# A change to a kernel

A Trainium2 kernel in Tile for eight cores. Each change is traced through the code before it is run; then its result is given, and at the end why.

## The inputs

From the reference program:

~~~python
D_MODEL = 1024
BATCH = 1
SEQ = 1024
DEPTH = 1
EPS = 1e-5
D_SSD = D_MODEL
SSD_HEAD_DIM = 64
SSD_HEADS = D_SSD // SSD_HEAD_DIM
SSD_GROUPS = 2
SSD_HEADS_PER_GROUP = SSD_HEADS // SSD_GROUPS
SSD_STATE = 128
CONV_WIDTH = 4
CHUNK = 128
D_XBC = D_SSD + 2 * SSD_GROUPS * SSD_STATE
D_ATTN = D_MODEL
ATTN_HEADS = 8
ATTN_QK_DIM = 64
ATTN_V_DIM = D_ATTN // ATTN_HEADS
D_QK = ATTN_HEADS * 2 * ATTN_QK_DIM
Q_BLOCK = 128
D_MIX = D_SSD + D_ATTN
SPLITS = [D_SSD,
          D_SSD + D_XBC,
          D_SSD + D_XBC + SSD_HEADS,
          D_SSD + D_XBC + SSD_HEADS + D_QK,
          D_SSD + D_XBC + SSD_HEADS + 2 * D_QK,
          D_SSD + D_XBC + SSD_HEADS + 2 * D_QK + D_ATTN]
D_IN_PROJ = SPLITS[-1] + D_ATTN
kernel_name = 'hybrid_ssd_diffattn_block'
_drawn_inputs = setup_float32
def setup_float32(seed: int = 0) -> dict:
    key = jax.random.key(0)
    ks = jax.random.split(key, 18)
    f32 = jnp.float32
    x = jax.random.normal(ks[0], (BATCH, SEQ, D_MODEL), f32)
    norm_gain = 1.0 + 0.02 * jax.random.normal(ks[1], (DEPTH, D_MODEL), f32)
    w_in = jax.random.normal(ks[2], (DEPTH, D_MODEL, D_IN_PROJ), f32) * D_MODEL ** -0.5
    conv_w = jax.random.normal(ks[3], (DEPTH, CONV_WIDTH, D_XBC), f32) * CONV_WIDTH ** -0.5
    conv_b = 0.02 * jax.random.normal(ks[4], (DEPTH, D_XBC), f32)
    u = jax.random.uniform(ks[5], (DEPTH, SSD_HEADS), f32)
    dt0 = jnp.exp(u * (math.log(0.1) - math.log(0.001)) + math.log(0.001))
    dt_bias = dt0 + jnp.log(-jnp.expm1(-dt0))
    a_log = jnp.log(jax.random.uniform(ks[6], (DEPTH, SSD_HEADS), f32, 1.0, 16.0))
    d_skip = 1.0 + 0.1 * jax.random.normal(ks[7], (DEPTH, SSD_HEADS), f32)
    ssd_norm_gain = 1.0 + 0.02 * jax.random.normal(ks[8], (DEPTH, D_SSD), f32)
    lambda_q1 = 0.1 * jax.random.normal(ks[9], (DEPTH, ATTN_QK_DIM), f32)
    lambda_k1 = 0.1 * jax.random.normal(ks[10], (DEPTH, ATTN_QK_DIM), f32)
    lambda_q2 = 0.1 * jax.random.normal(ks[11], (DEPTH, ATTN_QK_DIM), f32)
    lambda_k2 = 0.1 * jax.random.normal(ks[12], (DEPTH, ATTN_QK_DIM), f32)
    subln_gain = 1.0 + 0.02 * jax.random.normal(ks[13], (DEPTH, ATTN_V_DIM), f32)
    w_out = jax.random.normal(ks[14], (DEPTH, D_MIX, D_MODEL), f32) * D_MIX ** -0.5
    final_norm_gain = 1.0 + 0.02 * jax.random.normal(ks[15], (D_MODEL,), f32)
    return {'x': x, 'norm_gain': norm_gain, 'w_in': w_in, 'conv_w': conv_w,
            'conv_b': conv_b, 'dt_bias': dt_bias, 'a_log': a_log, 'd_skip': d_skip,
            'ssd_norm_gain': ssd_norm_gain, 'lambda_q1': lambda_q1,
            'lambda_k1': lambda_k1, 'lambda_q2': lambda_q2, 'lambda_k2': lambda_k2,
            'subln_gain': subln_gain, 'w_out': w_out, 'final_norm_gain': final_norm_gain}
def setup_float32(seed=0):
    import zlib
    import numpy as np
    out = dict(_drawn_inputs(seed))
    spreads = {}
    factors = {'conv_b': 3.783,
     'ssd_norm_gain': 21.381,
     'lambda_q1': 35.295,
     'lambda_k1': 51.372,
     'lambda_k2': 29.048,
     'subln_gain': 39.536,
     'final_norm_gain': 8.181,
     'lambda_q2': 8.0}
    for name, (base, spread) in spreads.items():
        noise = np.random.default_rng([zlib.crc32(name.encode()), seed]).standard_normal(out[name].shape)
        drawn = base * np.exp(spread * noise) if base else spread * noise
        out[name] = __import__('jax').numpy.asarray(drawn.astype(out[name].dtype))
    for name, factor in factors.items():
        out[name] = (out[name] * factor).astype(out[name].dtype)
    return out
def setup_inputs():
    return {k: jnp.asarray(v).astype(jnp.bfloat16) for k, v in setup_float32(0).items()}
~~~

## The kernel

This version passes the check below. Parts that the changes do not touch are left out, as marked.

~~~python
import ml_dtypes
import numpy as np
import concourse.bass as bass
from concourse import mybir
F32 = mybir.dt.float32
BF16 = mybir.dt.bfloat16
ALU = mybir.AluOpType
ACTF = mybir.ActivationFunctionType
PE = mybir.EngineType.PE
DVE = mybir.EngineType.DVE
ACT = mybir.EngineType.Activation
POOL = mybir.EngineType.Pool
NOSYNC = mybir.DependencyInfo(mybir.DependencyClass.NoSync, mybir.DependencyReason.DATA)
SYNC = mybir.DependencyInfo(mybir.DependencyClass.Sync, mybir.DependencyReason.DATA)
SHARD8 = ("core_a", "core_b", "hbm")
EPS = 1e-5
LAMBDA_INIT = 0.2
P = 128
HALF = 512
NEG = -1.0e30
OSC = 2.0 ** -8
OMAX = 1.6e18
OOVF = 3.4028235e38 * OSC * OSC
def input_shard_spec():
    return {
        "dt_bias": (None, SHARD8),
        "a_log": (None, SHARD8),
        "d_skip": (None, SHARD8),
    }
ORDER = """
d d d d d d a2 a2 d d a0 a0 d d a2 d d d a3 a0 a2 t a3 d a0 d d a0 d d a3 a1 d a0 a0 a1 a1 a2 d a1 d
a0 a2 s0 d a7 a3 a7 a3 d a0 s0 d a4 a4 a1 d a4 s0 s0 s0 a4 d s0 a3 s0 a0 a2 s0 a5 d s0 a3 a5 a5 s0 d
d d a3 s0 a4 a5 a1 s0 a1 d a4 d a4 a0 a1 a5 s0 a6 d a5 d a1 a2 a3 a0 a6 a0 s1 a2 a6 s1 a1 a4 a4 s0
a5 a4 a6 a4 d a5 a3 s0 s0 s1 a4 a1 a2 d s1 s1 a5 a6 a6 a5 s0 a4 a7 a5 a2 a1 d a2 a1 a3 s1 p0 s1 a6
o0 a2 s1 a3 o0 a7 a3 d s1 s1 a4 s1 a5 s1 o0 a6 a4 s1 o0 a6 s1 a5 a7 o0 a5 a4 s1 a7 a4 a5 f0 a6 a5 a7
a6 f0 s1 a5 a7 f0 s1 f0 a6 p1 a6 a7 o1 a7 a7 o1 a6 o1 o1 a6 a7 f1 a7 o1 a7 a6 o2 a6 f1 a7 o2 a7 f1
a7 o2 f1 o2 f2 o2 f2 f2 f2
"""
WARM = (11, 4, 6)
def _tables():
    i = np.arange(P)
    ident = np.eye(P, dtype=np.float32)
    triu = (i[:, None] <= i[None, :]).astype(np.float32)
    pat64 = (i[:, None] % 64 == i[None, :] % 64).astype(np.float32) / 1024.0
    pat32 = (i[:, None] % 32 == i[None, :] % 32).astype(np.float32) / 1024.0
    small = np.concatenate([ident, triu], axis=1).astype(ml_dtypes.bfloat16)
    pats = np.concatenate([pat64, pat32], axis=1)
    bias = (8.0 * 2.0 ** -(np.arange(8) + 1.0)).astype(np.float32)[:, None]
    mask = np.ones((8, 6), np.float32)
    mask[0, 0:3] = 0.0
    return small, pats, bias, mask
def kernel(tc, ins, outs):
# ... lines 53 to 57 left out
    pats_t = nc.inline_tensor(pats_np, name="tbl_pats")
    bias_t = nc.inline_tensor(bias_np, name="tbl_bias")
    mask_t = nc.inline_tensor(mask_np, name="tbl_mask")
    pid = nc.partition_id()
    from contextlib import ExitStack
    with ExitStack() as es:
        const = es.enter_context(tc.sbuf_pool(name="const", bufs=1))
        work = es.enter_context(tc.sbuf_pool(name="work", bufs=2))
        psA = es.enter_context(tc.psum_pool(name="psA", bufs=2))
        psD = es.enter_context(tc.psum_pool(name="psD", bufs=2))
        psS = es.enter_context(tc.psum_pool(name="psS", bufs=2))
        psW = es.enter_context(tc.psum_pool(name="psW", bufs=2))
        es.enter_context(tc.manual_schedule(engines={PE, DVE, ACT, POOL, mybir.EngineType.SP}))
        def act(out_, in_, func, **kw):
            return nc.scalar.activation(out_, in_, func, **kw)
        def gated(inst, after):
            tc.add_manual_dep(inst.ins, after.ins.name, SYNC, reason="bandwidth order")
            return inst
        def chain(prev, cur):
            return cur
        def bc(ap, shape):
            return ap.to_broadcast(shape)
        def silu_tanh(out_, z, t):
            nc.vector.scalar_tensor_tensor(out_, t, 1.0, z, ALU.add, ALU.mult)
        wsec = {}
        def wtile(name, n):
            t = const.tile([P, 8, n], BF16, name=f"w_{name}")
            wsec[name] = t
            return t
        def wload(eng, dst, off, k0=0, k1=8):
            return eng.dma_start(out=dst, in_=w_in[0, k0 * P:k1 * P, off].rearrange("(k p) n -> p k n", p=P))
        w_bc = wtile("bc", 512)
        w4 = const.tile([P, 4, 8, 128], BF16, name="w4")
        w_q, w_k, w_xs, w_zs = (w4[:, i, :, :] for i in range(4))
        wn = wtile("n", 258)
        kT = [const.tile([P, HALF], BF16, name=f"kT{i}") for i in range(2)]
        vN = [const.tile([P, 4, P], BF16, name=f"vN{i}") for i in range(2)]
        snd_bc = const.tile([P, 8, 2, 2, 64], BF16, name="snd_bc")
        rcv_bc = const.tile([P, 2, 2, 8, 64], BF16, name="rcv_bc")
        rcv_s = [const.tile([P, 8, 64], BF16, name=f"rcv_s{i}") for i in range(2)]
        snd_s = [const.tile([P, 8, 64], BF16, name=f"snd_s{i}") for i in range(2)]
        PIECES = [(0, 64), (512, 32), (768, 32)]
        snd_a = [const.tile([P, 8, n], BF16, name=f"snd_a{i}") for i, (_, n) in enumerate(PIECES)]
        rcv_a = [const.tile([P, 8, n], BF16, name=f"rcv_a{i}") for i, (_, n) in enumerate(PIECES)]
        snd_o = [const.tile([P, n * 8], BF16, name=f"snd_o{i}") for i, (_, n) in enumerate(PIECES)]
        rcv_o = [w_bc] + [w4[:, 2 * i:2 * i + 2, :, :].rearrange("p a k n -> p (a k n)").rearrange("p (r f) -> p r f", r=8) for i in range(2)]
        st = const.tile([P, 2, P], F32, name="st")
        stb = const.tile([P, 9, P], BF16, name="stb")
        xT = [const.tile([P, 8, 8, 64], BF16, name=f"xT{i}") for i in range(2)]
        xsR = [const.tile([P, 3 + HALF], BF16, name=f"xsR{i}") for i in range(2)]
        D = [dict() for _ in range(2)]
        shared = [t[:] for t in xT + [rcv_bc] + rcv_s + rcv_a + rcv_o[:1]] + rcv_o[1:]
        cc = es.enter_context(tc.collective(replica_groups=[list(range(8))], shared_outs=shared, sems=11))
        sem_i = [0]
        def exchange(dst, src, **kw):
            s = cc.sems[sem_i[0]]
            sem_i[0] += 1
            inc = cc.remote_dma_broadcast_einops(dst, src, remote_sem=s, **kw)
            return lambda: cc.wait_inc(s, inc, acquire=[dst])
        xo = const.tile([P, 1024], BF16, name="xo")
        xh = const.tile([P, 1024], BF16, name="xh")
        ngrow = const.tile([8, P], BF16, name="ngrow")
        grow = const.tile([9, P], BF16, name="grow")
        cwr = const.tile([4, 640], BF16, name="cwr")
        hmask = const.tile([P, 1], F32, name="hmask")
        small = const.tile([P, 256], BF16, name="small")
        patsT = const.tile([P, 256], F32, name="patsT")
        dtb = const.tile([P, 2], BF16, name="dtb")
        alog = const.tile([P, 2], BF16, name="alog")
        dsk = const.tile([P, 1], BF16, name="dsk")
        cb_row = const.tile([P, 5, 128], BF16, name="cb_row")
        conv_w, conv_b = ins["conv_w"], ins["conv_b"]
        ident, triu = small[:, 0:128], small[:, 128:256]
        ones = const.tile([P, 1], BF16, name="ones")
        mhalf = const.tile([P, 8], F32, name="mhalf")
        nc.vector.memset(mhalf[:], -0.5)
        warm = const.tile([P, 1], F32, name="warm")
        act(warm[:], mhalf[:, 0:1], ACTF.Tanh)
        wo = const.tile([P, 16, 1024], BF16, name="wo")
        nc.vector.memset(wo[:, 2, 0:512], 0.0)
        nc.vector.memset(cb_row[:], 0.0)
        nc.vector.memset(ones[:], 1.0)
        def warm_pe(n):
            pw = psW.tile([P, 512], F32, name="pw")
            for _ in range(n):
                nc.tensor.matmul(pw[:], wo[:, 2, 0:128], wo[:, 2, 0:512], start=True, stop=True)
        warm_pe(WARM[0])
        nc.sync.dma_start(out=xo[0:64, :], in_=x[0, bass.ds(pid * 64, 64), :])
        nc.scalar.dma_start(out=xo[64:128, :], in_=x[0, bass.ds(pid * 64 + HALF, 64), :])
        nc.sync.dma_start(out=small[:], in_=small_t[:, :])
        wload(nc.sync, w_bc[:, 0:2, :], slice(2048, 2560), 0, 2)
        nc.scalar.dma_start(out=cwr[:, 128:640], in_=conv_w[0, :, 1024:1536])
        nc.scalar.dma_start(out=ngrow[:], in_=ins["norm_gain"][0, :].rearrange("(k p) -> k p", p=P))
        nc.scalar.dma_start(out=cb_row[0:1, 1:5, :].rearrange("o b p -> o (b p)"), in_=conv_b[0:1, 1024:1536])
        nc.gpsimd.dma_start(out=xh[0:3, :], in_=x[0, bass.ds((pid * 64 + 1021) % 1024, 3), :])
        nc.gpsimd.dma_start(out=xh[3:6, :], in_=x[0, bass.ds(pid * 64 + 509, 3), :])
        nc.gpsimd.dma_start(out=hmask[0:6, :], in_=mask_t[bass.ds(pid, 1), :].rearrange("a p -> p a"))
        slope = const.tile([P, 1], F32, name="slope")
        nc.gpsimd.dma_start(out=slope[:], in_=bias_t[bass.ds(pid, 1), 0].partition_broadcast(P))
        nc.gpsimd.dma_start(out=cwr[:, 0:128], in_=conv_w[0, :, bass.ds(pid * 128, 128)])
        for k0 in (2, 4, 6):
            wload(nc.sync, w_bc[:, k0:k0 + 2, :], slice(2048, 2560), k0, k0 + 2)
        wload(nc.sync, w_q, bass.ds(pid * 128 + 2576, 128))
        lamv = const.tile([P, 4, 64], BF16, name="lamv")
        pats = {64: patsT[:, 0:128], 32: patsT[:, 128:256]}
        cols = const.tile([P, 52], F32, name="cols")
        diag = const.tile([P, 5, 4, P], BF16, name="diag")
        def build_diag(blocks):
            for b in blocks:
                for t in range(4):
                    c = 32 + 4 * b + t
                    if t % 2:
                        act(diag[:, b, t, :], ident, ACTF.Copy, scale=cols[:, c:c + 1])
                    else:
                        nc.vector.tensor_scalar(diag[:, b, t, :], ident, cols[:, c:c + 1], None, ALU.mult)
        dtbf = const.tile([P, 2], F32, name="dtbf")
        dskf = const.tile([P, 1], F32, name="dskf")
        aneg = const.tile([P, 2], F32, name="aneg")
        lprod = const.tile([P, 2, 64], F32, name="lprod")
        lsum = const.tile([P, 2], F32, name="lsum")
        lneg = const.tile([P, 1], F32, name="lneg")
        lexp = const.tile([P, 2], F32, name="lexp")
        sgh = const.tile([P, 8], F32, name="sgh")
        ag4 = const.tile([P, 1], F32, name="ag4")
        def small_consts():
            nc.vector.tensor_copy(dtbf[:], dtb[:])
            nc.vector.tensor_copy(dskf[:], dsk[:])
            act(aneg[:], alog[:], ACTF.Exp)
            nc.vector.tensor_scalar(aneg[:], aneg[:], -1.0, None, ALU.mult)
            for i in range(2):
                nc.vector.tensor_tensor_reduce(lprod[:, i, :], lamv[:, 2 * i, :], lamv[:, 2 * i + 1, :], 1.0, 0.0, ALU.mult, ALU.add, lsum[:, i:i + 1])
            act(lexp[:], lsum[:], ACTF.Exp)
            nc.vector.scalar_tensor_tensor(lneg[:], lexp[:, 1:2], -LAMBDA_INIT, lexp[:, 0:1], ALU.add, ALU.subtract)
            nc.vector.tensor_scalar(lneg[:], lneg[:], OSC, None, ALU.mult)
            nc.vector.tensor_scalar(sgh[:], cols[:, 8:16], 0.5, None, ALU.mult)
            nc.vector.tensor_scalar(ag4[:], cols[:, 16:17], 0.5 * (1.0 - LAMBDA_INIT), None, ALU.mult)
        ss = work.tile([P, 2], F32, name="ss")
        junk = wo[:, 0, :]
        act(junk[:, 0:512], xo[:, 0:512], ACTF.Square, accum_out=ss[:, 0:1])
        nc.vector.tensor_tensor_reduce(junk[:, 512:1024], xo[:, 512:1024], xo[:, 512:1024], 1.0, 1024 * EPS, ALU.mult, ALU.add, ss[:, 1:2])
        ms = work.tile([P, 1], F32, name="ms")
        nc.vector.tensor_scalar(ms[:], ss[:, 0:1], ss[:, 1:2], 1.0 / 1024, ALU.add, ALU.mult)
        rs = work.tile([P, 1], F32, name="rs")
        nc.gpsimd.tensor_tensor(rs[:], ms[:], mhalf[:, 0:1], ALU.pow)
        hss_ = work.tile([P, 1], F32, name="hss_")
# ... lines 203 to 208 left out
        prow = psD.tile([P, 24], BF16, name="pd")
# ... lines 210 to 215 left out
        rdg = const.tile([P, P], BF16, name="rdg")
        nc.vector.tensor_scalar(rdg[:], ident, rs[:], None, ALU.mult)
        xoT = const.tile([P, 8, 2, 67], BF16, name="xoT")
        ng_b = cols[:, 0:8].unsqueeze(2)
        pts = []
        for h in range(2):
            hs = slice(h * 64, (h + 1) * 64)
            pt = psA.tile([P, 8, 64], F32, name="ps")
# ... lines 224 to 227 left out
        hms = work.tile([P, 1], F32, name="ms")
        nc.vector.tensor_scalar(hms[0:6, :], hss_[0:6, :], 1.0 / 1024, EPS, ALU.mult, ALU.add)
        hrs = work.tile([P, 1], F32, name="rs")
        nc.gpsimd.tensor_tensor(hrs[0:6, :], hms[0:6, :], mhalf[0:6, 0:1], ALU.pow)
        gate0 = nc.vector.tensor_tensor(xoT[:, :, 0, 3:67], pts[0][:], bc(ng_b, [P, 8, 64]), ALU.mult)
        wait_x0 = None
        wait_x0 = exchange(xT[0][:], xoT[:, :, 0, 3:67], repeat="R p k t -> S p k R t")
        nc.vector.tensor_tensor(xoT[:, :, 1, 3:67], pts[1][:], bc(ng_b, [P, 8, 64]), ALU.mult)
        hdg = const.tile([6, 6], BF16, name="hdg")
        nc.vector.tensor_scalar(hdg[:], ident[0:6, 0:6], hrs[0:6, :], hmask[0:6, :], ALU.mult, ALU.mult)
        ph = psA.tile([P, 8, 2, 3], F32, name="ps")
# ... lines 239 to 242 left out
        build_diag((1, 2, 3, 4))
        nc.gpsimd.dma_start(out=cb_row[0:1, 0, :], in_=conv_b[0:1, bass.ds(pid * 128, 128)])
        nc.gpsimd.dma_start(out=grow[0:8, :], in_=ins["ssd_norm_gain"][0, :].rearrange("(k p) -> k p", p=P))
        nc.gpsimd.dma_start(out=grow[8:9, :], in_=ins["subln_gain"][0:1, :])
# ... lines 247 to 249 left out
        biasT = const.tile([P, 1024], F32, name="biasT")
        nc.gpsimd.iota(biasT[:], [[1, 1024]], base=-896, channel_multiplier=-1, allow_small_or_imprecise_dtypes=True)
        nc.gpsimd.tensor_scalar(biasT[:], biasT[:], slope[:], 1.0, ALU.mult, ALU.mult)
        nc.gpsimd.affine_select(biasT[:], biasT[:], [[-1, 1024]], ALU.is_ge, NEG, base=896, channel_multiplier=1)
        gated(wload(nc.sync, w_k, bass.ds(pid * 128 + 3600, 128)), gate0)
        wload(nc.sync, wn[:, :, 256:258], bass.ds(pid * 2 + 2560, 2))
        wload(nc.sync, wn[:, :, 0:128], bass.ds(pid * 128 + 4624, 128))
        wload(nc.sync, wn[:, :, 128:256], bass.ds(pid * 128 + 5648, 128))
        for i, nm in enumerate(("lambda_q1", "lambda_k1", "lambda_q2", "lambda_k2")):
            nc.sync.dma_start(out=lamv[:, i, :], in_=ins[nm][0, :].partition_broadcast(P))
        wload(nc.sync, w_xs, bass.ds(pid * 128 + 1024, 128))
        wload(nc.sync, w_zs, bass.ds(pid * 128, 128))
        nc.vector.tensor_scalar(cb_row[:, 1:5, :], cb_row[:, 1:5, :], 0.5, None, ALU.mult)
        raw = work.tile([P, 4, 2, 67], BF16, name="bcraw", bufs=1)
        for bp in range(2):
            pr = psA.tile([P, 2, 2, 67], F32, name="ps")
            prev = None
            for b in range(2):
                bb = 2 * bp + b
                for k in range(8):
                    prev = chain(prev, nc.tensor.matmul(pr[:, b, :, :], w_bc[:, k, bb * P:(bb + 1) * P], xoT[:, k, :, :], start=(k == 0), stop=(k == 7)))
            if bp == 0:
                act(raw[:, 0:2, :, :], pr[:], ACTF.Copy)
            else:
                nc.vector.tensor_copy(raw[:, 2:4, :, :], pr[:])
        pc = psA.tile([P, 4, 2, 64], F32, name="ps")
        prev = None
        for b in range(4):
            for t in range(4):
                prev = chain(prev, nc.tensor.matmul(pc[:, b, :, :], diag[:, 1 + b, t, :], raw[:, b, :, t:t + 64], start=(t == 0), stop=False))
            prev = chain(prev, nc.tensor.matmul(pc[:, b, :, :], cb_row[:, 1 + b, :], bc(ones[:], [P, 128]), start=False, stop=True))
        e = work.tile([P, 512], F32, name="xse")
        pcf = pc[:].rearrange("p b h t -> p (b h t)")
        act(e[:], pcf, ACTF.Tanh)
        sv = work.tile([P, 512], BF16, name="bcs", bufs=1)
        silu_tanh(sv[:], pcf, e[:])
        svv = sv[:].rearrange("p (b g n) -> p b g n", b=2, g=2)
        for g in range(2):
            nc.vector.tensor_copy(snd_bc[:, g * 4:(g + 1) * 4].rearrange("p s b h t -> p s b (h t)"), svv[:, :, g, :].unsqueeze(1).to_broadcast([P, 4, 2, 128]))
        wait_bc = exchange(rcv_bc[:], snd_bc[:], rearrange="R p S b h t -> S p b h R t")
        wait_x1 = exchange(xT[1][:], xoT[:, :, 1, 3:67], repeat="R p k t -> S p k R t")
        wait_x0()
        wait_bc()
        wait_x1()
        xres = [const.tile([P, n * 8], BF16, name=f"xres{i}") for i, (_, n) in enumerate(PIECES)]
        gfs = {n: const.tile([P, n * 8], BF16, name=f"gf{n}") for n in (64, 32)}
        def late_consts():
            prow2 = psD.tile([P, 16], BF16, name="pd")
            nc.tensor.transpose(prow2[:, 0:9], grow[:], ident[0:9, 0:9])
            nc.tensor.transpose(prow2[:, 12:16], cwr[:, 0:P], ident[0:4, 0:4])
            nc.vector.tensor_copy(cols[:, 8:17], prow2[:, 0:9])
            nc.vector.tensor_scalar(cols[:, 32:36], prow2[:, 12:16], 0.5, None, ALU.mult)
            build_diag((0,))
            nc.vector.tensor_scalar(cb_row[:, 0, :], cb_row[:, 0, :], 0.5, None, ALU.mult)
            small_consts()
        def late_loads():
            for q4 in range(4):
                gated(nc.sync.dma_start(out=wo[:, q4 * 4:(q4 + 1) * 4, :], in_=w_out[0, q4 * 512:(q4 + 1) * 512, :].rearrange("(r p) d -> p r d", p=P)), D[0]["v_done"])
            for (t0, n), t in zip(PIECES, xres):
                f = n * 8
                for j in range(P // n):
                    nc.sync.dma_start(out=t[j * n:(j + 1) * n, :], in_=x[0, bass.ds(pid * n + t0, n), j * f:(j + 1) * f])
            for n, t in gfs.items():
                f = n * 8
                for j in range(P // n):
                    nc.sync.dma_start(out=t[j * n:(j + 1) * n, :], in_=ins["final_norm_gain"][j * f:(j + 1) * f].partition_broadcast(n))
            nc.sync.dma_start(out=patsT[:], in_=pats_t[:, :])
        def proj_T(hf, w):
            pq = psA.tile([P, HALF], F32, name="ps")
            for k in range(8):
                nc.tensor.matmul(pq[:], w[:, k, :], xT[hf][:, k, :, :], start=(k == 0), stop=(k == 7))
            return pq
        def stage_proj(hf):
# ... lines 323 to 325 left out
            d["qT"] = work.tile([P, HALF], BF16, name="qT")
            act(d["qT"][:], pq[:], ACTF.Copy)
            yield
            pk = proj_T(hf, w_k)
            yield
            act(kT[hf][:], pk[:], ACTF.Copy)
            yield
            if hf == 0:
                late_consts()
                yield
            d["sza"] = work.tile([P, 4, P], BF16, name="sza")
            n = 258 if hf == 0 else 256
            for b in range(4):
                pn = psA.tile([P, n], F32, name="ps")
                for k in range(8):
                    nc.tensor.matmul(pn[:], xT[hf][:, k, 2 * b:2 * b + 2, :].rearrange("p r t -> p (r t)"), wn[:, k, 0:n], start=(k == 0), stop=(k == 7))
                yield
                d["v_done"] = act(vN[hf][:, b, :], pn[:, 0:128], ACTF.Copy)
                e = work.tile([P, P], F32, name="zae")
                act(e[:], pn[:, 128:256], ACTF.Tanh, scale=0.5)
                silu_tanh(d["sza"][:, b, :], pn[:, 128:256], e[:])
                if hf == 0:
                    nc.vector.tensor_tensor(dtr[:, b, :], pn[:, 256:258], dtbf[:], ALU.add)
                yield
        dtr = const.tile([P, 8, 2], F32, name="dtr")
        def stage_dt():
            pn = psD.tile([P, 4, 2], F32, name="pd")
            prev = None
            for b in range(4):
                for k in range(8):
                    prev = chain(prev, nc.tensor.matmul(pn[:, b, :], xT[1][:, k, 2 * b:2 * b + 2, :].rearrange("p r t -> p (r t)"), wn[:, k, 256:258], start=(k == 0), stop=(k == 7)))
            nc.vector.tensor_tensor(dtr[:, 4:8, :], pn[:], dtbf[:].unsqueeze(1).to_broadcast([P, 4, 2]), ALU.add)
            ab = work.tile([P, 16], F32, name="ab", bufs=1)
            dtrf = dtr[:].rearrange("p c h -> p (c h)")
            nc.vector.scalar_tensor_tensor(ab[:], dtrf, -1.0, dtrf, ALU.mult, ALU.max)
            act(ab[:], ab[:], ACTF.Exp, scale=-1.0)
            act(ab[:], ab[:], ACTF.Ln, bias=1.0)
            dt = work.tile([P, 16], F32, name="dt", bufs=1)
            nc.vector.scalar_tensor_tensor(dt[:], dtrf, 0.0, ab[:], ALU.max, ALU.add)
            adt = work.tile([P, 8, 2], F32, name="adt", bufs=1)
            nc.vector.tensor_tensor(adt[:], dt[:].rearrange("p (c h) -> p c h", h=2), aneg[:].unsqueeze(1).to_broadcast([P, 8, 2]), ALU.mult)
            hi = work.tile([P, 16], BF16, name="adth", bufs=1)
            adtf = adt[:].rearrange("p c h -> p (c h)")
            nc.vector.tensor_copy(hi[:], adtf)
            lo = work.tile([P, 16], BF16, name="adtl", bufs=1)
            nc.vector.tensor_tensor(lo[:], adtf, hi[:], ALU.subtract)
            for hf in range(2):
                for nm, t in (("dt", dt), ("hi", hi), ("lo", lo)):
                    D[hf][nm] = t[:, hf * 8:(hf + 1) * 8]
        def stage_xz(hf):
            d = D[hf]
            px = proj_T(hf, w_xs)
            yield
            act(xsR[hf][:, 3:3 + HALF], px[:], ACTF.Copy)
            if hf == 0:
                nc.vector.tensor_copy(xsR[1][:, 0:3], xsR[0][:, HALF:HALF + 3])
            yield
            pz = proj_T(hf, w_zs)
            yield
            e2 = work.tile([P, HALF], F32, name="xse")
            act(e2[:], pz[:], ACTF.Tanh, scale=0.5)
            d["szs"] = work.tile([P, HALF], BF16, name="szs")
            silu_tanh(d["szs"][:], pz[:], e2[:])
            yield
            pc = psA.tile([P, HALF], F32, name="ps")
            for t in range(4):
                nc.tensor.matmul(pc[:], diag[:, 0, t, :], xsR[hf][:, t:t + HALF], start=(t == 0), stop=False)
            nc.tensor.matmul(pc[:], cb_row[:, 0, :], bc(ones[:], [P, HALF]), start=False, stop=True)
            yield
            e = work.tile([P, HALF], F32, name="xse")
            act(e[:], pc[:], ACTF.Tanh)
            d["xs"] = work.tile([P, HALF], BF16, name="xsS")
            silu_tanh(d["xs"][:], pc[:], e[:])
            yield
        def tok_view(t, hf):
            if hf == 0:
                return t[:].rearrange("p s t -> p (s t)")
            return t[:].rearrange("p s (q t) -> p q s t", q=2)
        def stage_ssd(hf):
            d = D[hf]
            BT = rcv_bc[:, 0, hf, :, :].rearrange("p r t -> p (r t)")
            CT = rcv_bc[:, 1, hf, :, :].rearrange("p r t -> p (r t)")
            pa = psD.tile([P, 8], F32, name="pd")
            nc.tensor.matmul(pa[:], triu, d["hi"], start=True, stop=False)
            nc.tensor.matmul(pa[:], triu, d["lo"], start=False, stop=True)
            acs = work.tile([P, 8], F32, name="acs")
            nc.vector.tensor_copy(acs[:], pa[:])
            L = work.tile([P, 2, 4, P], BF16, name="L", bufs=1)
            ecs = work.tile([P, 2, 4, P], BF16, name="ecs", bufs=1)
            fin = work.tile([P, 2, 4, 2], F32, name="fin")
            for h in range(2):
                pb = psD.tile([P, 4, P], F32, name="pd")
                seg = work.tile([P, 4, P], F32, name="seg", bufs=1)
# ... lines 419 to 433 left out
            fe = work.tile([P, 2, 4, 2], F32, name="fe")
            act(fe[:], fin[:], ACTF.Exp)
            pcb = psD.tile([P, 4, P], F32, name="pd")
# ... lines 437 to 441 left out
            cbm = work.tile([P, 4, P], BF16, name="cbm", bufs=1)
            nc.vector.tensor_tensor(cbm[:], pcb[:], triu.unsqueeze(1).to_broadcast([P, 4, P]), ALU.mult)
            M = work.tile([P, 2, 4, P], BF16, name="M", bufs=1)
# ... lines 445 to 447 left out
            pxb = psD.tile([P, 8, P], BF16, name="pd")
# ... lines 449 to 457 left out
            bn = work.tile([P, 4, P], BF16, name="bn", bufs=1)
            act(bn[:], pbn, ACTF.Copy)
            xdt = work.tile([P, 8, 64], BF16, name="xdt")
            nc.vector.tensor_tensor(xdt[:], pxn, d["dt"].unsqueeze(2).to_broadcast([P, 8, 64]), ALU.mult)
            yield
            xdd = work.tile([P, 8, 64], BF16, name="xdd", bufs=1)
            nc.gpsimd.tensor_tensor(xdd[:], xdt[:], fe[:, 1, :, :].rearrange("p c h -> p (c h)").unsqueeze(2).to_broadcast([P, 8, 64]), ALU.mult)
            yield
            pst = psD.tile([P, 4, P], F32, name="pd")
# ... lines 467 to 477 left out
            py = psD.tile([P, 4, P], F32, name="pd")
# ... lines 479 to 486 left out
            t1 = work.tile([P, HALF], BF16, name="yt1", bufs=1)
# ... lines 488 to 490 left out
            else:
                q = lambda a: a.rearrange("p (q s t) -> p q s t", q=2, s=8)
                nc.vector.tensor_tensor(tok_view(snd_s[hf], hf), q(t1[:]), q(d["szs"][:]), ALU.mult)
            d["wait_s"] = exchange(rcv_s[hf][:], snd_s[hf][:], rearrange="R p S t -> S p R t")
            yield
        def CTd_of(d):
            if "CTd" not in d:
                d["CTd"] = work.tile([P, 2, HALF], BF16, name="CTd", bufs=1)
            return d["CTd"]
        att_wait = {}
        def attn(i):
            hf, b = divmod(i, 4)
            d = D[hf]
            nk = (i + 1) * P
            sn = work.tile([P, 2, 1024], F32, name="sn", bufs=3)
            nmx = work.tile([P, 2, 2], F32, name="nmx", bufs=4)
            nch = (nk + 511) // 512
            for ch in range(nch):
                k0, k1 = ch * 512, min(nk, ch * 512 + 512)
                pss = []
                for m in range(2):
                    ms_ = slice(m * 64, (m + 1) * 64)
                    ps = psS.tile([P, 512], F32, name="S")
                    nc.tensor.matmul(ps[:, 0:k1 - k0], d["qT"][ms_, b * P:(b + 1) * P], kT[ch][ms_, 0:k1 - k0], start=True, stop=True)
                    pss.append(ps)
                yield
                for m in range(2):
                    init = 3.0e38 if ch == 0 else nmx[:, m, ch - 1:ch]
                    t0 = 896 - i * P + k0
                    nc.vector.tensor_tensor_reduce(sn[:, m, k0:k1], pss[m][:, 0:k1 - k0], biasT[:, t0:t0 + k1 - k0], -0.125, init, ALU.add, ALU.min, nmx[:, m, ch:ch + 1])
                yield
            E = work.tile([P, 2, 1024], BF16, name="E", bufs=3)
            rsum = work.tile([P, 2], F32, name="rsum", bufs=3)
            for m in range(2):
                act(E[:, m, 0:nk], sn[:, m, 0:nk], ACTF.Exp, scale=-1.0, bias=nmx[:, m, nch - 1:nch], accum_out=rsum[:, m:m + 1])
                yield
            rr = work.tile([P, 2], F32, name="rr", bufs=3)
            nc.vector.reciprocal(rr[:], rsum[:])
            dg = work.tile([P, 2, P], BF16, name="dg", bufs=3)
            nc.gpsimd.tensor_scalar(dg[:, 0, :], ident, rr[:, 0:1], OSC, ALU.mult, ALU.mult)
            nc.gpsimd.tensor_scalar(dg[:, 1, :], ident, rr[:, 1:2], lneg[:], ALU.mult, ALU.mult)
            yield
            wT = work.tile([P, 8, P], BF16, name="wT")
            for g0 in range(0, i + 1, 4):
                g1 = min(i + 1, g0 + 4)
                pw = psW.tile([P, 4, P], F32, name="pw")
# ... lines 537 to 539 left out
                yield
                act(wT[:, g0:g1, :], pw[:, 0:g1 - g0, :], ACTF.Copy)
                yield
            po = psW.tile([P, P], F32, name="pw")
            for j in range(i + 1):
                nc.tensor.matmul(po[:], wT[:, j, :], vN[j // 4][:, j % 4, :], start=(j == 0), stop=(j == i))
            osq = work.tile([P, P], BF16, name="osq")
            oss = work.tile([P, 1], F32, name="oss", bufs=3)
            oc = work.tile([P, P], BF16, name="oc", bufs=3)
            yield
            nc.vector.tensor_scalar(oc[:], po[:], OMAX, -OMAX, ALU.min, ALU.max)
            act(osq[:], oc[:], ACTF.Square, accum_out=oss[:])
            yield
            om = work.tile([P, 1], F32, name="om")
            nc.vector.tensor_scalar(om[:], oss[:], 1.0 / 128, EPS * OSC * OSC, ALU.mult, ALU.add)
            orr = work.tile([P, 1], F32, name="orr")
            nc.gpsimd.tensor_tensor(orr[:], om[:], mhalf[:, 0:1], ALU.pow)
            yield
            om2 = work.tile([P, 1], F32, name="om2")
            nc.vector.scalar_tensor_tensor(om2[:], oss[:], OOVF, orr[:], ALU.is_le, ALU.mult)
            ya = work.tile([P, P], BF16, name="ya")
            nc.vector.scalar_tensor_tensor(ya[:], oc[:], om2[:], d["sza"][:, b, :], ALU.mult, ALU.mult)
            yield
            pt_ = psW.tile([P, P], BF16, name="pw")
            nc.tensor.transpose(pt_[:], ya[:], ident)
            yield
            pc_ = 0 if i < 4 else 1 + (i - 4) // 2
            n = PIECES[pc_][1]
            r = P // n
            o = (i % 4 if i < 4 else i % 2) * r
            nc.vector.tensor_scalar(snd_a[pc_][:, o:o + r, :].rearrange("p s t -> p (s t)"), pt_[:], ag4[:], None, ALU.mult)
            if o + r == 8:
                att_wait[pc_] = exchange(rcv_a[pc_][:], snd_a[pc_][:], rearrange="R p S t -> S p R t")
            yield
        def out_mm(ps_, act_ap, r0, cnt, wbase, n):
            f = n * 8
            for r in range(cnt):
                for j in range(P // n):
                    nc.tensor.matmul(ps_[j * n:(j + 1) * n, 0:f], act_ap[:, r0 + r, :], wo[:, wbase + r, j * f:(j + 1) * f], start=(r == 0), stop=(r == cnt - 1))
        accs = {}
        def prep_s(hf):
            d = D[hf]
            d["wait_s"]()
            t2 = work.tile([P, 8, 64], BF16, name="t2")
            nc.vector.tensor_tensor(t2[:], rcv_s[hf][:], rcv_s[hf][:], ALU.mult)
            rg = work.tile([P, 8, 64], BF16, name="rg")
            nc.gpsimd.tensor_tensor(rg[:], rcv_s[hf][:], bc(sgh[:].unsqueeze(2), [P, 8, 64]), ALU.mult)
            d["t2"], d["rg"] = t2, rg
        def stage_out_s(pi):
# ... lines 589 to 593 left out
            pss = psA.tile([P, 2], F32, name="ps")
# ... lines 595 to 600 left out
            ms_ = work.tile([P, 2], F32, name="sms")
            nc.vector.tensor_scalar(ms_[:], pss[:], 0.25 / 512, EPS, ALU.mult, ALU.add)
            rs_ = work.tile([P, 2], F32, name="srs")
            nc.gpsimd.tensor_tensor(rs_[:], ms_[:], mhalf[:, 0:2], ALU.pow)
            prev_acc = xres[pi]
            for g in range(2):
                po = psA.tile([P, HALF], F32, name="ps")
                out_mm(po, d["rg"][:, :, ts], g * 4, 4, g * 4, n)
                yield
                acc = work.tile([P, HALF], F32, name=f"acc{g}", bufs=1 if g == 0 else 2)
# ... lines 611 to 613 left out
        def stage_out_a(pi):
# ... lines 615 to 617 left out
            po = psA.tile([P, HALF], F32, name="ps")
            out_mm(po, rcv_a[pi], 0, 8, 8, n)
            yield
            h = work.tile([P, HALF], F32, name="xse")
            nc.vector.tensor_tensor(h[:, 0:f], po[:, 0:f], accs[pi][:, 0:f], ALU.add)
            hs_ = work.tile([P, HALF], BF16, name="hsq", bufs=1)
            hss = work.tile([P, 1], F32, name="hss")
            act(hs_[:, 0:f], h[:, 0:f], ACTF.Square, accum_out=hss[:])
            yield
            pm = psA.tile([P, 1], F32, name="ps")
            nc.tensor.matmul(pm[:], pats[n], hss[:], start=True, stop=True)
            yield
            hm = work.tile([P, 1], F32, name="hm")
            nc.vector.tensor_scalar(hm[:], pm[:], EPS, None, ALU.add)
            hr = work.tile([P, 1], F32, name="hr")
# ... lines 633 to 639 left out
        def stage_late():
            late_loads()
            yield
        def stage_dts():
            stage_dt()
            yield
        def stage_prep(hf):
            prep_s(hf)
            yield
        def dense():
            for hf in range(2):
                yield from stage_proj(hf)
                if hf == 0:
                    yield from stage_late()
                yield from stage_xz(hf)
        gens = {f"a{i}": attn(i) for i in range(8)}
        gens.update({f"s{i}": stage_ssd(i) for i in range(2)})
        gens.update({f"p{i}": stage_prep(i) for i in range(2)})
        gens.update({f"o{i}": stage_out_s(i) for i in range(3)})
        gens.update({f"f{i}": stage_out_a(i) for i in range(3)})
        gens.update({"d": dense(), "t": stage_dts()})
        for tok in ORDER.split():
            next(gens[tok])
        for tok, g in gens.items():
            assert next(g, None) is None and not list(g), tok
~~~

## The check

Each version is built for the chip and then run in the instruction-level simulator with its race detector on. The run must end, and the outputs must be finite and agree with the reference within bounds. A version can fail by a data race, a semaphore race, a deadlock, NaN or inf, wrong values, a read of memory that it has not written, or a refusal by the build. The simulator fills memory that was never written with NaN and refuses most reads of bytes that still belong to an earlier tile. Tile gives a tile its slot at its first write; tiles of one tag take their slots in the order in which the code first writes them, while other ready work may be reordered; a deadlock over slots is found when the kernel is built.

## Change 1, to the kernel above

~~~diff
--- before.py
+++ after.py
@@ -23,7 +23,6 @@
 OOVF = 3.4028235e38 * OSC * OSC
 def input_shard_spec():
     return {
-        "dt_bias": (None, SHARD8),
         "a_log": (None, SHARD8),
         "d_skip": (None, SHARD8),
     }
@@ -31,10 +30,10 @@
 d d d d d d a2 a2 d d a0 a0 d d a2 d d d a3 a0 a2 t a3 d a0 d d a0 d d a3 a1 d a0 a0 a1 a1 a2 d a1 d
 a0 a2 s0 d a7 a3 a7 a3 d a0 s0 d a4 a4 a1 d a4 s0 s0 s0 a4 d s0 a3 s0 a0 a2 s0 a5 d s0 a3 a5 a5 s0 d
 d d a3 s0 a4 a5 a1 s0 a1 d a4 d a4 a0 a1 a5 s0 a6 d a5 d a1 a2 a3 a0 a6 a0 s1 a2 a6 s1 a1 a4 a4 s0
-a5 a4 a6 a4 d a5 a3 s0 s0 s1 a4 a1 a2 d s1 s1 a5 a6 a6 a5 s0 a4 a7 a5 a2 a1 d a2 a1 a3 s1 p0 s1 a6
-o0 a2 s1 a3 o0 a7 a3 d s1 s1 a4 s1 a5 s1 o0 a6 a4 s1 o0 a6 s1 a5 a7 o0 a5 a4 s1 a7 a4 a5 f0 a6 a5 a7
-a6 f0 s1 a5 a7 f0 s1 f0 a6 p1 a6 a7 o1 a7 a7 o1 a6 o1 o1 a6 a7 f1 a7 o1 a7 a6 o2 a6 f1 a7 o2 a7 f1
-a7 o2 f1 o2 f2 o2 f2 f2 f2
+a5 a4 a6 a4 a5 a3 s0 s0 s1 a4 a1 a2 s1 s1 a5 a6 a6 a5 s0 a4 a7 a5 a2 a1 a2 a1 a3 s1 p0 s1 a6 o0 a2
+s1 a3 o0 a7 a3 s1 s1 a4 s1 a5 s1 o0 a6 a4 s1 o0 a6 s1 a5 a7 o0 a5 a4 s1 a7 a4 a5 f0 a6 a5 a7 a6 f0
+s1 a5 a7 f0 s1 f0 a6 p1 a6 a7 o1 a7 a7 o1 a6 o1 o1 a6 a7 f1 a7 o1 a7 a6 o2 a6 f1 a7 o2 a7 f1 a7 o2
+f1 o2 f2 o2 f2 f2 f2
 """
 WARM = (11, 4, 6)
 def _tables():
@@ -89,7 +88,10 @@
         w_bc = wtile("bc", 512)
         w4 = const.tile([P, 4, 8, 128], BF16, name="w4")
         w_q, w_k, w_xs, w_zs = (w4[:, i, :, :] for i in range(4))
-        wn = wtile("n", 258)
+        wn = wtile("n", 256)
+        wdt = wtile("dt", 16)
+        snd_dt = const.tile([P, 8, 2], F32, name="snd_dt")
+        rcv_dt = const.tile([P, 8, 2], F32, name="rcv_dt")
         kT = [const.tile([P, HALF], BF16, name=f"kT{i}") for i in range(2)]
         vN = [const.tile([P, 4, P], BF16, name=f"vN{i}") for i in range(2)]
         snd_bc = const.tile([P, 8, 2, 2, 64], BF16, name="snd_bc")
@@ -106,23 +108,23 @@
         xT = [const.tile([P, 8, 8, 64], BF16, name=f"xT{i}") for i in range(2)]
         xsR = [const.tile([P, 3 + HALF], BF16, name=f"xsR{i}") for i in range(2)]
         D = [dict() for _ in range(2)]
-        shared = [t[:] for t in xT + [rcv_bc] + rcv_s + rcv_a + rcv_o[:1]] + rcv_o[1:]
-        cc = es.enter_context(tc.collective(replica_groups=[list(range(8))], shared_outs=shared, sems=11))
+        shared = [t[:] for t in xT + [rcv_bc, rcv_dt] + rcv_s + rcv_a + rcv_o[:1]] + rcv_o[1:]
+        cc = es.enter_context(tc.collective(replica_groups=[list(range(8))], shared_outs=shared, sems=12))
         sem_i = [0]
         def exchange(dst, src, **kw):
             s = cc.sems[sem_i[0]]
             sem_i[0] += 1
             inc = cc.remote_dma_broadcast_einops(dst, src, remote_sem=s, **kw)
             return lambda: cc.wait_inc(s, inc, acquire=[dst])
-        xo = const.tile([P, 1024], BF16, name="xo")
-        xh = const.tile([P, 1024], BF16, name="xh")
+        wo = const.tile([P, 16, 1024], BF16, name="wo")
+        xo, xh = wo[:, 3, :], wo[:, 4, :]
         ngrow = const.tile([8, P], BF16, name="ngrow")
         grow = const.tile([9, P], BF16, name="grow")
         cwr = const.tile([4, 640], BF16, name="cwr")
         hmask = const.tile([P, 1], F32, name="hmask")
         small = const.tile([P, 256], BF16, name="small")
         patsT = const.tile([P, 256], F32, name="patsT")
-        dtb = const.tile([P, 2], BF16, name="dtb")
+        dtb = const.tile([P, 16], BF16, name="dtb")
         alog = const.tile([P, 2], BF16, name="alog")
         dsk = const.tile([P, 1], BF16, name="dsk")
         cb_row = const.tile([P, 5, 128], BF16, name="cb_row")
@@ -133,7 +135,6 @@
         nc.vector.memset(mhalf[:], -0.5)
         warm = const.tile([P, 1], F32, name="warm")
         act(warm[:], mhalf[:, 0:1], ACTF.Tanh)
-        wo = const.tile([P, 16, 1024], BF16, name="wo")
         nc.vector.memset(wo[:, 2, 0:512], 0.0)
         nc.vector.memset(cb_row[:], 0.0)
         nc.vector.memset(ones[:], 1.0)
@@ -157,6 +158,7 @@
         nc.gpsimd.dma_start(out=cwr[:, 0:128], in_=conv_w[0, :, bass.ds(pid * 128, 128)])
         for k0 in (2, 4, 6):
             wload(nc.sync, w_bc[:, k0:k0 + 2, :], slice(2048, 2560), k0, k0 + 2)
+        wload(nc.sync, wdt[:], slice(2560, 2576))
         wload(nc.sync, w_q, bass.ds(pid * 128 + 2576, 128))
         lamv = const.tile([P, 4, 64], BF16, name="lamv")
         pats = {64: patsT[:, 0:128], 32: patsT[:, 128:256]}
@@ -170,7 +172,6 @@
                         act(diag[:, b, t, :], ident, ACTF.Copy, scale=cols[:, c:c + 1])
                     else:
                         nc.vector.tensor_scalar(diag[:, b, t, :], ident, cols[:, c:c + 1], None, ALU.mult)
-        dtbf = const.tile([P, 2], F32, name="dtbf")
         dskf = const.tile([P, 1], F32, name="dskf")
         aneg = const.tile([P, 2], F32, name="aneg")
         lprod = const.tile([P, 2, 64], F32, name="lprod")
@@ -180,7 +181,6 @@
         sgh = const.tile([P, 8], F32, name="sgh")
         ag4 = const.tile([P, 1], F32, name="ag4")
         def small_consts():
-            nc.vector.tensor_copy(dtbf[:], dtb[:])
             nc.vector.tensor_copy(dskf[:], dsk[:])
             act(aneg[:], alog[:], ACTF.Exp)
             nc.vector.tensor_scalar(aneg[:], aneg[:], -1.0, None, ALU.mult)
@@ -252,14 +252,18 @@
         nc.gpsimd.tensor_scalar(biasT[:], biasT[:], slope[:], 1.0, ALU.mult, ALU.mult)
         nc.gpsimd.affine_select(biasT[:], biasT[:], [[-1, 1024]], ALU.is_ge, NEG, base=896, channel_multiplier=1)
         gated(wload(nc.sync, w_k, bass.ds(pid * 128 + 3600, 128)), gate0)
-        wload(nc.sync, wn[:, :, 256:258], bass.ds(pid * 2 + 2560, 2))
         wload(nc.sync, wn[:, :, 0:128], bass.ds(pid * 128 + 4624, 128))
-        wload(nc.sync, wn[:, :, 128:256], bass.ds(pid * 128 + 5648, 128))
+        nc.sync.dma_start(out=patsT[:], in_=pats_t[:, :])
         for i, nm in enumerate(("lambda_q1", "lambda_k1", "lambda_q2", "lambda_k2")):
             nc.sync.dma_start(out=lamv[:, i, :], in_=ins[nm][0, :].partition_broadcast(P))
         wload(nc.sync, w_xs, bass.ds(pid * 128 + 1024, 128))
         wload(nc.sync, w_zs, bass.ds(pid * 128, 128))
+        wload(nc.sync, wn[:, :, 128:256], bass.ds(pid * 128 + 5648, 128))
         nc.vector.tensor_scalar(cb_row[:, 1:5, :], cb_row[:, 1:5, :], 0.5, None, ALU.mult)
+        pdt = psD.tile([P, 16], F32, name="pd")
+        for h in range(2):
+            for k in range(8):
+                nc.tensor.matmul(pdt[h * 64:(h + 1) * 64, :], xoT[:, k, h, 3:67], wdt[:, k, :], start=(k == 0), stop=(k == 7))
         raw = work.tile([P, 4, 2, 67], BF16, name="bcraw", bufs=1)
         for bp in range(2):
             pr = psA.tile([P, 2, 2, 67], F32, name="ps")
@@ -270,6 +274,14 @@
                     prev = chain(prev, nc.tensor.matmul(pr[:, b, :, :], w_bc[:, k, bb * P:(bb + 1) * P], xoT[:, k, :, :], start=(k == 0), stop=(k == 7)))
             if bp == 0:
                 act(raw[:, 0:2, :, :], pr[:], ACTF.Copy)
+                dtr = const.tile([P, 16], F32, name="dtr")
+                nc.vector.tensor_tensor(dtr[:], pdt[:], dtb[:], ALU.add)
+                ab = work.tile([P, 16], F32, name="ab", bufs=1)
+                nc.vector.scalar_tensor_tensor(ab[:], dtr[:], -1.0, dtr[:], ALU.mult, ALU.max)
+                act(ab[:], ab[:], ACTF.Exp, scale=-1.0)
+                act(ab[:], ab[:], ACTF.Ln, bias=1.0)
+                nc.vector.scalar_tensor_tensor(snd_dt[:].rearrange("p r h -> p (r h)"), dtr[:], 0.0, ab[:], ALU.max, ALU.add)
+                wait_dt = exchange(rcv_dt[:], snd_dt[:], rearrange="R p S t -> S p R t")
             else:
                 nc.vector.tensor_copy(raw[:, 2:4, :, :], pr[:])
         pc = psA.tile([P, 4, 2, 64], F32, name="ps")
@@ -313,7 +325,6 @@
                 f = n * 8
                 for j in range(P // n):
                     nc.sync.dma_start(out=t[j * n:(j + 1) * n, :], in_=ins["final_norm_gain"][j * f:(j + 1) * f].partition_broadcast(n))
-            nc.sync.dma_start(out=patsT[:], in_=pats_t[:, :])
         def proj_T(hf, w):
             pq = psA.tile([P, HALF], F32, name="ps")
             for k in range(8):
@@ -333,35 +344,38 @@
             if hf == 0:
                 late_consts()
                 yield
+            pv = psA.tile([P, 4, P], F32, name="ps")
+            for b2 in range(2):
+                tok_major(pv, hf, b2, wn, 0)
+                yield
+            d["v_done"] = act(vN[hf][:], pv[:], ACTF.Copy)
+            yield
+        def stage_za(hf):
+            d = D[hf]
+            pz = psA.tile([P, 4, P], F32, name="ps")
+            for b2 in range(2):
+                tok_major(pz, hf, b2, wn, 128)
+                yield
+            e = work.tile([P, HALF], F32, name="xse")
+            pzf = pz[:].rearrange("p b n -> p (b n)")
+            act(e[:], pzf, ACTF.Tanh, scale=0.5)
             d["sza"] = work.tile([P, 4, P], BF16, name="sza")
-            n = 258 if hf == 0 else 256
-            for b in range(4):
-                pn = psA.tile([P, n], F32, name="ps")
+            silu_tanh(d["sza"][:].rearrange("p b n -> p (b n)"), pzf, e[:])
+            yield
+        def tok_major(ps_, hf, b2, w, c0):
+            for b in (2 * b2, 2 * b2 + 1):
                 for k in range(8):
-                    nc.tensor.matmul(pn[:], xT[hf][:, k, 2 * b:2 * b + 2, :].rearrange("p r t -> p (r t)"), wn[:, k, 0:n], start=(k == 0), stop=(k == 7))
-                yield
-                d["v_done"] = act(vN[hf][:, b, :], pn[:, 0:128], ACTF.Copy)
-                e = work.tile([P, P], F32, name="zae")
-                act(e[:], pn[:, 128:256], ACTF.Tanh, scale=0.5)
-                silu_tanh(d["sza"][:, b, :], pn[:, 128:256], e[:])
-                if hf == 0:
-                    nc.vector.tensor_tensor(dtr[:, b, :], pn[:, 256:258], dtbf[:], ALU.add)
-                yield
-        dtr = const.tile([P, 8, 2], F32, name="dtr")
+                    nc.tensor.matmul(ps_[:, b, :], xT[hf][:, k, 2 * b:2 * b + 2, :].rearrange("p r t -> p (r t)"), w[:, k, c0:c0 + P], start=(k == 0), stop=(k == 7))
         def stage_dt():
-            pn = psD.tile([P, 4, 2], F32, name="pd")
-            prev = None
-            for b in range(4):
-                for k in range(8):
-                    prev = chain(prev, nc.tensor.matmul(pn[:, b, :], xT[1][:, k, 2 * b:2 * b + 2, :].rearrange("p r t -> p (r t)"), wn[:, k, 256:258], start=(k == 0), stop=(k == 7)))
-            nc.vector.tensor_tensor(dtr[:, 4:8, :], pn[:], dtbf[:].unsqueeze(1).to_broadcast([P, 4, 2]), ALU.add)
-            ab = work.tile([P, 16], F32, name="ab", bufs=1)
-            dtrf = dtr[:].rearrange("p c h -> p (c h)")
-            nc.vector.scalar_tensor_tensor(ab[:], dtrf, -1.0, dtrf, ALU.mult, ALU.max)
-            act(ab[:], ab[:], ACTF.Exp, scale=-1.0)
-            act(ab[:], ab[:], ACTF.Ln, bias=1.0)
+            wait_dt()
+            pn = psD.tile([P, 16], F32, name="pd")
+            for h in range(2):
+                for e2 in range(2):
+                    hs = slice(h * 64, (h + 1) * 64)
+                    src = rcv_dt[hs, :, :].rearrange("p (c e) h -> p c e h", e=2)[:, :, e2, :]
+                    nc.tensor.matmul(pn[e2 * 64:(e2 + 1) * 64, h * 8:(h + 1) * 8].rearrange("p (c h) -> p c h", h=2), patsT[hs, 0:64], src, start=True, stop=True)
             dt = work.tile([P, 16], F32, name="dt", bufs=1)
-            nc.vector.scalar_tensor_tensor(dt[:], dtrf, 0.0, ab[:], ALU.max, ALU.add)
+            nc.vector.tensor_scalar(dt[:], pn[:], 1024.0, None, ALU.mult)
             adt = work.tile([P, 8, 2], F32, name="adt", bufs=1)
             nc.vector.tensor_tensor(adt[:], dt[:].rearrange("p (c h) -> p c h", h=2), aneg[:].unsqueeze(1).to_broadcast([P, 8, 2]), ALU.mult)
             hi = work.tile([P, 16], BF16, name="adth", bufs=1)
@@ -503,7 +517,7 @@
             d = D[hf]
             nk = (i + 1) * P
             sn = work.tile([P, 2, 1024], F32, name="sn", bufs=3)
-            nmx = work.tile([P, 2, 2], F32, name="nmx", bufs=4)
+            nmx = work.tile([P, 2, 2], F32, name="nmx", bufs=8)
             nch = (nk + 511) // 512
             for ch in range(nch):
                 k0, k1 = ch * 512, min(nk, ch * 512 + 512)
@@ -520,11 +534,11 @@
                     nc.vector.tensor_tensor_reduce(sn[:, m, k0:k1], pss[m][:, 0:k1 - k0], biasT[:, t0:t0 + k1 - k0], -0.125, init, ALU.add, ALU.min, nmx[:, m, ch:ch + 1])
                 yield
             E = work.tile([P, 2, 1024], BF16, name="E", bufs=3)
-            rsum = work.tile([P, 2], F32, name="rsum", bufs=3)
+            rsum = work.tile([P, 2], F32, name="rsum", bufs=8)
             for m in range(2):
                 act(E[:, m, 0:nk], sn[:, m, 0:nk], ACTF.Exp, scale=-1.0, bias=nmx[:, m, nch - 1:nch], accum_out=rsum[:, m:m + 1])
                 yield
-            rr = work.tile([P, 2], F32, name="rr", bufs=3)
+            rr = work.tile([P, 2], F32, name="rr", bufs=8)
             nc.vector.reciprocal(rr[:], rsum[:])
             dg = work.tile([P, 2, P], BF16, name="dg", bufs=3)
             nc.gpsimd.tensor_scalar(dg[:, 0, :], ident, rr[:, 0:1], OSC, ALU.mult, ALU.mult)
@@ -544,18 +558,18 @@
             for j in range(i + 1):
                 nc.tensor.matmul(po[:], wT[:, j, :], vN[j // 4][:, j % 4, :], start=(j == 0), stop=(j == i))
             osq = work.tile([P, P], BF16, name="osq")
-            oss = work.tile([P, 1], F32, name="oss", bufs=3)
+            oss = work.tile([P, 1], F32, name="oss", bufs=8)
             oc = work.tile([P, P], BF16, name="oc", bufs=3)
             yield
             nc.vector.tensor_scalar(oc[:], po[:], OMAX, -OMAX, ALU.min, ALU.max)
             act(osq[:], oc[:], ACTF.Square, accum_out=oss[:])
             yield
-            om = work.tile([P, 1], F32, name="om")
+            om = work.tile([P, 1], F32, name="om", bufs=8)
             nc.vector.tensor_scalar(om[:], oss[:], 1.0 / 128, EPS * OSC * OSC, ALU.mult, ALU.add)
-            orr = work.tile([P, 1], F32, name="orr")
+            orr = work.tile([P, 1], F32, name="orr", bufs=8)
             nc.gpsimd.tensor_tensor(orr[:], om[:], mhalf[:, 0:1], ALU.pow)
             yield
-            om2 = work.tile([P, 1], F32, name="om2")
+            om2 = work.tile([P, 1], F32, name="om2", bufs=8)
             nc.vector.scalar_tensor_tensor(om2[:], oss[:], OOVF, orr[:], ALU.is_le, ALU.mult)
             ya = work.tile([P, P], BF16, name="ya")
             nc.vector.scalar_tensor_tensor(ya[:], oc[:], om2[:], d["sza"][:, b, :], ALU.mult, ALU.mult)
@@ -652,6 +666,7 @@
                 if hf == 0:
                     yield from stage_late()
                 yield from stage_xz(hf)
+                yield from stage_za(hf)
         gens = {f"a{i}": attn(i) for i in range(8)}
         gens.update({f"s{i}": stage_ssd(i) for i in range(2)})
         gens.update({f"p{i}": stage_prep(i) for i in range(2)})
~~~

### Trace

**Step 1. The hunks, in order.**
- `input_shard_spec` loses `dt_bias`, so each core gets all 16 biases.
- `ORDER` loses four `d` tokens.
- `wn` shrinks to 256 columns. New are `wdt` [P,8,16] and the F32 tiles `snd_dt` and `rcv_dt`, both [P,8,2].
- `shared` gains `rcv_dt`; `sems` goes from 11 to 12.
- `xo` and `xh` become views of `wo[:, 3, :]` and `wo[:, 4, :]`; `wo` is created earlier.
- `dtb` is widened to 16 columns; `dtbf` goes.
- The `patsT` and `wn` loads move, and `wdt` is loaded.
- `pdt` (tag `pd`) gets 16 matmuls; `dtr`, `ab`, `snd_dt` and one exchange follow.
- `stage_proj` uses one `pv`; `stage_za` and `tok_major` are new; `stage_dt` gathers from `rcv_dt` into `pn` (tag `pd`).
- Several small `work` tags get `bufs=8`; `dense` gains `stage_za`.

**Step 2. Does the token count fit the generators?** The old `ORDER` holds 38 `d`: 21 on its first line, 7 on the second, 6 on the third and 4 later. The printed old yields are 12 + 1 + 6 + 11 + 6 = 36; the opening of `stage_proj` is left out, and one yield per half there gives 38. In the new code half 0 has 4 + 1 + 3, then 1, 6 and 3, making 18. Half 1 has 7 + 6 + 3 = 16. The total is 34, and 38 − 4 = 34. The final assertion holds on that reading.

**Step 3. Are dictionary entries and tiles set before use?** The new `d` numbers are: qT0 at 2, kT0 at 4, `late_consts` at 5, `v_done` at 8, `late_loads` at 9, xs0 at 15, sza0 at 18, qT1 at 20, kT1 at 22, vN1 at 25, xs1 at 31, sza1 at 34. The first `a2` comes after `d` 6, so qT0 and kT0 exist. `t` comes after `d` 13, with `aneg` made at 5. The first `s0` follows `d` 21 and needs xs0 (15). The first `a7` follows `d` 22. `s1` starts after `d` 34. `a0` reaches its eighth step, the `po` product, at the start of the second line, after vN0 at 8. `late_loads` reads `D[0]["v_done"]` one step after it is set. This closes.

**Step 4. Can a slot wait form a cycle?** `pv` takes a `ps` slot at `d` 6 and `act(vN[hf][:], pv[:], ACTF.Copy)` frees it at `d` 8. The `pz` of `stage_za` is freed by its Tanh and `silu_tanh` two steps after its first write. No other `ps` tile is first written in between, since `dense` runs alone on that tag until `o0`, after every `d`. `xse` tiles are consumed at once. `pdt` is written before `pr` and read by `nc.vector.tensor_tensor(dtr[:], pdt[:], dtb[:], ALU.add)`; the `pr` tiles are on another tag. Nothing circular is printed.

**Step 5. Do the `wo` views clash?** `junk` is row 0, the warm-up operand is row 2, `xo` row 3 and `xh` row 4, all disjoint. `late_loads` overwrites rows 0 to 15; it goes to the same tile `wo`, so its accesses are tracked against the earlier reads, and it is further held by `gated(..., D[0]["v_done"])`. The out-of-print transposes of `xo` and `xh` are earlier in program order. This closes on tile tracking.

**Step 6. Semaphores.** The exchanges are x0, dt, bc, x1, two of `snd_s`, three of `snd_a`, and three for `snd_o` in left-out lines: 12 against `sems=12`. Each takes its own `cc.sems[sem_i[0]]`, in the same program order on every core. `wait_dt()` stands in `stage_dt` before `rcv_dt` is read, with `acquire=[dst]`. This closes.

**Step 7. `pdt`.** For h = 0 the output is partitions 0–63, for h = 1 64–127; the stationary operand is `xoT[:, k, h, 3:67]`, 128 rows by 64 columns, and the moving one `wdt[:, k, :]`, 16 columns. Both use all 128 rows, hence only different column tiles. The Trainium skill's PSUM page lets different column tiles write disjoint partitions of a bank together. The first-matmul clear goes by quadrants written, so h = 1 does not clear h = 0. The load of `dtb` is among left-out lines; its destination name still exists.

**Step 8. Values of the dt gather.** Sender R holds token `hf*512 + R*64 + t` on partition `hf*64 + t`. Head 2S + j goes to core S, so `rcv_dt[p, R, j]` is right. With R = 2c + e, the target is row `e*64 + t`, column `hf*8 + 2c + j`. `patsT[hs, 0:64]` is identity/1024 for both halves, and `1024.0` undoes it exactly. `patsT` is now loaded on SP before `stage_dt`, so the bytes have a writer. The arithmetic closes.

**Step 9. Where do the four matmuls of `pn` land in the array?** The line is
`nc.tensor.matmul(pn[e2 * 64:(e2 + 1) * 64, h * 8:(h + 1) * 8]..., patsT[hs, 0:64], src, start=True, stop=True)`.
- (h, e2) = (0, 0): operands at partitions 0–63, output partitions 0–63, columns 0–7.
- (0, 1): operands at 0–63, output 64–127, columns 0–7.
- (1, 0): operands at 64–127, output 0–63, columns 8–15.
- (1, 1): operands at 64–127, output 64–127, columns 8–15.

`pn` is 64 bytes per partition, one bank. So the row tile at 0 and the row tile at 64 both write quadrants 0–1 of that bank, and again quadrants 2–3.

Does program order on the engine protect this? The tensor-engine page of the Trainium skill has matmuls on different row groups start about 4 ns apart and overlap; completion in order does not separate their writes in time. Its PSUM page says different row tiles may not access one bank at the same time, that software must synchronise them, and that two such writes of one tiling mode into one bank and quadrant raise a collision. Disjoint columns do not help.

Does anything printed order (0, 1) and (1, 0), or (0, 0) and (1, 0)? All four stand back to back on the tensor engine, with no wait, no dependency call and no reader between. Two tensor-engine writes into one tile get queue order only.

The neighbouring pattern in `attn` also slices operands by 64 rows with `ms_`, but there each `m` has its own `ps` tile, hence its own bank. `out_mm` shifts only output partitions, so it changes column tiles. The new `pn` is the printed place where two row tiles share a bank.

**Step 10. Remaining places.** Space falls: `xo` and `xh` free 4 KiB and `zae` goes, against a few hundred bytes of new tiles and the added slots of the small `work` tags with `bufs=8`. `tok_major` uses full rows and writes four column ranges of one bank in turn, each group closed by `stop` before the next opens, so cleared bits harm nothing.

**Step 11. Weighing.** Order, slots, semaphores, values and space all close. The fault of step 9 does not depend on timing between engines: the four unordered matmuls are adjacent in every schedule. The forecast is a PSUM bank conflict between the h = 0 and h = 1 matmuls of `pn` in `stage_dt`, reported as a race. The values themselves would be right if the writes were apart.

Verdict before the run: it fails with a data race (chance of passing: 13 in 100).

### Result

The version failed with a data race.

~~~text
concourse.bass_interp.WorkerRaceCondition: Worker process crashed during simulation: 1 (exit code 1), 2 (exit code 1), 3 (exit code 1), 4 (exit code 1), 5 (exit code 1), 6 (exit code 1), 7 (exit code 1), 8 (exit code 1)
Worker 1 raised bass_rust.PsumBankConflict: PSUM bank conflict (core 0): PE WRITE(pd_576) and the earlier PE WRITE(pd_576) both use PSUM bank 3, partitions 0-31, and nothing orders them: the earlier instruction is PE instruction #381 and engine PE is only synchronized with PE instructions through #344. PSUM collision: two Tensor Engine matmuls from different row tiles (stationary operands at SBUF partitions 0 and 64, tiling mode 64x64) write the same PSUM bank quadrant (partitions 0-63 and 0-63) without ordering. The PE array runs different row tiles of one tiling mode concurrently; on trn2 th [cut]
Prior Instruction I-577 :  PE Matmult wait:S[DMAHW2_88]>=48 out=[dt.float32@pd_576_set:[[16, 64], [1, 8]]] in=[dt.float32@rcv_dt_126_set:[[16, 64], [4, 4], [1, 2]], dt.float32@patsT_161_set:[[256, 64], [1, 64]]] start_tensor_calc=True stop_tensor_calc=True tile_size=(64, 64) tile_position=(0, 0)  layer=timed_kernel
Current Instruction I-579 :  PE Matmult out=[dt.float32@pd_576_set+8:[[16, 64], [1, 8]]] in=[dt.float32@rcv_dt_126_set+1024:[[16, 64], [4, 4], [1, 2]], dt.float32@patsT_161_set+16384:[[256, 64], [1, 64]]] start_tensor_calc=True stop_tensor_calc=True tile_size=(64, 64) tile_position=(64, 0)  layer=timed_kernel
Prior Instruction Traceback:
File "kernel.py", line 677, in kernel
next(gens[tok])
File "kernel.py", line 658, in stage_dts
stage_dt()
File "kernel.py", line 376, in stage_dt
nc.tensor.matmul(pn[e2 * 64:(e2 + 1) * 64, h * 8:(h + 1) * 8].rearrange("p (c h) -> p c h", h=2), patsT[hs, 0:64], src, start=True, stop=True)
Current Instruct
~~~

## Why change 1 failed

Another version passed the same check. Against the failing version:

~~~diff
--- before.py
+++ after.py
@@ -368,14 +368,14 @@
                     nc.tensor.matmul(ps_[:, b, :], xT[hf][:, k, 2 * b:2 * b + 2, :].rearrange("p r t -> p (r t)"), w[:, k, c0:c0 + P], start=(k == 0), stop=(k == 7))
         def stage_dt():
             wait_dt()
-            pn = psD.tile([P, 16], F32, name="pd")
+            dt = work.tile([P, 16], F32, name="dt", bufs=1)
             for h in range(2):
+                hs = slice(h * 64, (h + 1) * 64)
+                pn = psD.tile([P, 8], F32, name="pd")
                 for e2 in range(2):
-                    hs = slice(h * 64, (h + 1) * 64)
                     src = rcv_dt[hs, :, :].rearrange("p (c e) h -> p c e h", e=2)[:, :, e2, :]
-                    nc.tensor.matmul(pn[e2 * 64:(e2 + 1) * 64, h * 8:(h + 1) * 8].rearrange("p (c h) -> p c h", h=2), patsT[hs, 0:64], src, start=True, stop=True)
-            dt = work.tile([P, 16], F32, name="dt", bufs=1)
-            nc.vector.tensor_scalar(dt[:], pn[:], 1024.0, None, ALU.mult)
+                    nc.tensor.matmul(pn[e2 * 64:(e2 + 1) * 64, :].rearrange("p (c h) -> p c h", h=2), patsT[hs, 0:64], src, start=True, stop=True)
+                nc.vector.tensor_scalar(dt[:, h * 8:(h + 1) * 8], pn[:], 1024.0, None, ALU.mult)
             adt = work.tile([P, 8, 2], F32, name="adt", bufs=1)
             nc.vector.tensor_tensor(adt[:], dt[:].rearrange("p (c h) -> p c h", h=2), aneg[:].unsqueeze(1).to_broadcast([P, 8, 2]), ALU.mult)
             hi = work.tile([P, 16], BF16, name="adth", bufs=1)
~~~

In `stage_dt` all four matmuls write one tile, `pn = psD.tile([P, 16], F32, name="pd")`, at 64 bytes per partition in a single PSUM bank. `hs` moves their operands from SBUF partition 0 (h = 0) to 64 (h = 1). The array thus runs two row tiles in tiling mode 64x64.

The message pairs I-577 at `tile_position=(0, 0)` with I-579 at `(64, 0)`. Both write partitions 0-63 of bank 3, at columns 0-7 and 8-15. I-577 is PE instruction #381, and PE is synchronized with its own instructions only through #344. Nothing orders the two writes.

The deciding rule stands in the PSUM skill page and in the message: different row tiles of one tiling mode run concurrently and may not write one bank quadrant without ordering. Disjoint columns do not help.

The repair allocates `pn = psD.tile([P, 8], F32, name="pd")` inside the h loop. Each row tile gets its own tile. The two take different banks, or a reused slot waits for the `tensor_scalar` that reads the first. Within one tile only `e2` varies, which changes the column tile. This cures the fault.

A chip would be harmed: the skill page measured error 1004 for such writes at 4 or more fp32 columns, and here there are 8. This kernel on a chip: not run.

The trace in hindsight. The forecast was right, and by the real cause. Step 9 decided it: it listed the four operand and output ranges of `pn`, found one bank shared by the row tiles at 0 and 64, and noted that program order leaves their writes overlapping. The message names exactly its pair (0, 0) and (1, 0).

One sentence of step 4 is too broad: it says that `xse` tiles are consumed at once. The `h` of `stage_out_a` carries that tag too, and two yields stand between its write and `hr`, whose scaling of `h` is left out. This does not affect the verdict, since every `f` token comes after the last `d`, when `dense` has written its last `xse` tile. 

Recounted and holding: 38 old and 34 new `d`, 12 exchanges, 64 bytes for `pn`, 4 KiB freed by `xo` and `xh`.

Step 2 rested on one left-out yield per half. Steps 5, 6 and 7 leaned on left-out transposes, the `snd_o` exchanges and the `dtb` load. The passing version keeps all of these unchanged, which settles those doubts for the check only.

To carry over. When a change slices matmul operands at different start partitions while the outputs share one PSUM tile, list operand start, output partitions and bank for each matmul. Different row tiles of one tiling mode may not write one bank quadrant without a real ordering, even on disjoint columns; separate tiles keep them apart.
